# A change to a kernel

A Trainium2 kernel in Tile. Each change is traced through the code before it is run; then its result is given, and at the end why.

## The inputs

From the reference program:

~~~python
D_MODEL = 1024
BATCH = 1
SEQ = 512
DEPTH = 2
DEC_BATCH = 8
DEC_SEQ = 8
PAST_LEN = 4096
PAGE_SIZE = 128
N_AB = (DEPTH + 1) // 2
N_CD = DEPTH // 2
D_MIX = D_MODEL
EPS = 1e-6
GDN_HEADS = 4
GDN_DK = D_MODEL // 8
GDN_DV = D_MODEL // 8
GDN_CONV = 4
GDN_CHUNK = 64
D_A = GDN_HEADS * GDN_DV
D_QKV = GDN_HEADS * (2 * GDN_DK + GDN_DV)
SGU_CHUNK = 128
SGU_GROUPS = 4
D_B = D_MIX - D_A
SGU_GW = D_B // SGU_GROUPS
D_IN_AB = D_QKV + D_A + 2 * GDN_HEADS + 2 * D_B
AB_SPLITS = [D_QKV, D_QKV + D_A, D_QKV + D_A + GDN_HEADS, D_QKV + D_A + 2 * GDN_HEADS,
             D_QKV + D_A + 2 * GDN_HEADS + D_B]
POOL_WINDOWS = (2, 4, 8, 16)
POOL_GROUPS = len(POOL_WINDOWS)
D_C = D_MIX // 2
POOL_GW = D_C // POOL_GROUPS
POOL_BUF = max(POOL_WINDOWS) - 1
D_D = D_MIX - D_C
S5_GW = 16
S5_GROUPS = D_D // S5_GW
S5_STATE = 64
D_IN_CD = D_C + D_D
D_FF = 4 * D_MODEL
D_PLE = 256
kernel_name = 'hybrid_gdn_sgu_pool_s5_step'
_first_inputs = setup_inputs
~~~

The reference program's inputs, by name, type and shape:

~~~text
x_prompt: float32 [1, 512, 1024]
x_sample: float32 [8, 8, 1024]
state_conv: float32 [1, 8, 3, 1536]
state_delta: float32 [1, 8, 4, 128, 128]
state_pool: float32 [1, 8, 15, 512]
state_s5_re: float32 [1, 8, 32, 64]
state_s5_im: float32 [1, 8, 32, 64]
p_prompt: float32 [2, 1, 512, 256]
p_sample: float32 [2, 8, 8, 256]
norm_mix: float32 [2, 1024]
norm_ffn: float32 [2, 1024]
norm_pe: float32 [2, 1024]
norm_final: float32 [1024]
w_in_ab: float32 [1, 1024, 3080]
conv_qkv: float32 [1, 4, 1536]
a_log: float32 [1, 4]
dt_bias: float32 [1, 4]
norm_o: float32 [1, 128]
ln_v_gain: float32 [1, 512]
ln_v_bias: float32 [1, 512]
w_spatial: float32 [1, 4, 128, 128]
b_spatial: float32 [1, 4, 128]
w_out_ab: float32 [1, 1024, 1024]
w_in_cd: float32 [1, 1024, 1024]
w_pool: float32 [1, 4, 128, 128]
pool_scale: float32 [1, 512]
lam_re: float32 [1, 32, 64]
lam_im: float32 [1, 32, 64]
log_dt: float32 [1, 32]
b_re: float32 [1, 32, 64, 16]
b_im: float32 [1, 32, 64, 16]
c_re: float32 [1, 32, 16, 64]
c_im: float32 [1, 32, 16, 64]
d_skip: float32 [1, 512]
w_glu: float32 [1, 512, 512]
b_glu: float32 [1, 512]
w_out_cd: float32 [1, 1024, 1024]
w_ffn_up: float32 [2, 1024, 4096]
w_ffn_down: float32 [2, 4096, 1024]
w_pe_proj: float32 [2, 256, 1024]
w_pe_gate: float32 [2, 1024, 1024]
~~~

## The kernel

This version passes the check below. Parts that the changes do not touch are left out, as marked.

~~~python
import numpy as np
from contextlib import ExitStack, contextmanager, nullcontext
import concourse.bass as bass
import concourse.tile as tile
from concourse import mybir
F32 = mybir.dt.float32
F32R = mybir.dt.float32r
I32 = mybir.dt.int32
AF = mybir.ActivationFunctionType
ALU = mybir.AluOpType
PSUM = bass.MemoryType.PSUM
DRAM = bass.MemoryType.DRAM
MUL, ADD, SUB, MAX, MIN = ALU.mult, ALU.add, ALU.subtract, ALU.max, ALU.min
T = 576
HT = 288
KU = 4
NTS = [128, 603]
EPS = 1e-6
def last(gen):
    while True:
        try:
            next(gen)
        except StopIteration as e:
            return e.value
def f(ap):
    return ap.bitcast(F32)
def chain(*gens):
    for x in gens:
        yield from x
class Net:
    def __init__(self, tc, ctx, I, O):
        self.tc, self.nc, self.ctx, self.I, self.O = tc, tc.nc, ctx, I, O
        P = lambda name, bufs, **k: ctx.enter_context(tc.tile_pool(name=name, bufs=bufs, **k))
        self.keep = P("keep", 1)
        self.hp = P("hp", 10)
        self.xp = P("xp", 8)
        self.wp = P("wp", 3)
# ... lines 38 to 40 left out
        self.lo = nc.vector
        self.queue, self.share, self.ready = [], 1, []
        self.vec = self.keep.tile([128, I["vec"].shape[1]], F32, name="vec")
        self.ident = self.keep.tile([128, 128], F32, name="ident")
        self.ones = self.keep.tile([128, 128], F32, name="ones")
        self.epst = self.keep.tile([128, 1], F32, name="epst")
# ... lines 47 to 49 left out
    def banks(self, big, sm):
        pool = lambda n, b: self.tc.tile_pool(name=n, bufs=b, space=PSUM, reuse_waits="tile")
        with pool("sm", sm) as self.sm, pool("big", big) as self.big:
            yield
    def prime(self, ins=None):
        with self.tc.issue_after(ins.ins) if ins is not None else nullcontext():
            t = self.rp.tile([128, 1], F32, name="pr", tag="pr", bufs=1)
            self.nc.scalar.activation(t, self.epst, AF.Abs_reciprocal_sqrt)
    def unit(self, src, kt):
        if self.ready:
            return self.ready.pop(0)
        return self.split_unit(self.load_unit(src, kt))
    def load_unit(self, src, kt):
        raw = self.wp.tile([128, kt, 128], F32, name="wraw", tag="wraw", padded_shape=[128, KU, 128], bufs=4)
        self.last = self.nc.sync.dma_start(raw, src)
        self.flush(self.share)
        return raw
    def split_unit(self, raw):
        nc, kt = self.nc, raw.shape[1]
        ps = [128, KU, 128]
        hi = self.wp.tile([128, kt, 128], F32R, name="whi", tag="whi", padded_shape=ps)
        lo = self.wp.tile([128, kt, 128], F32R, name="wlo", tag="wlo", padded_shape=ps)
        nc.scalar.copy(hi, raw)
        self.lo.tensor_sub(lo, raw, f(hi))
        return hi, lo
    def later(self, out, src, axis, n):
        step = out.shape[axis] // n
        for k in range(n):
            s = (slice(None),) * axis + (slice(k * step, k * step + step),)
            self.queue.append((out[s], src[s]))
    def flush(self, n=None):
        for o, i in self.queue[:n]:
            self.late(o, i)
        del self.queue[:n]
    def late(self, out, src):
        with self.tc.issue_after(self.last.ins):
            return self.nc.sync.dma_start(out, src)
    def mm3(self, ps, hi, lo, x, start, stop, cs=(0, 1)):
        mm = self.nc.tensor.matmul
        xh, xl = x
        for c in cs:
            o = ps[:, c, 0:HT]
            s = slice(c * HT, (c + 1) * HT)
            mm(o, hi, xh[:, s], start=start, stop=False)
            mm(o, hi, xl[:, s], start=False, stop=False)
            self.pe_last = mm(o, lo, xh[:, s], start=False, stop=stop)
    def linear(self, src, xs, name="lin"):
        return last(self.pieces(src, xs, name))
    def pieces(self, src, xs, name="lin"):
        ps = self.big.tile([128, 2, 512], F32, name=name, tag="big")
        k, n = 0, len(xs)
        assert n == src.shape[1]
        for a in range(0, n, KU):
            kt = min(KU, n - a)
            hi, lo = self.unit(src[:, a:a + kt], kt)
            for j in range(kt):
                self.mm3(ps, hi[:, j, :], lo[:, j, :], xs[k], k == 0, k == n - 1)
                k += 1
            if k < n:
                yield
        return ps[:, :, 0:HT]
    def split(self, x, pool=None, tag="x"):
        pool = pool or self.xp
        hi = pool.tile([128, T], F32R, name=tag + "h", tag=tag + "h")
        lo = pool.tile([128, T], F32R, name=tag + "l", tag=tag + "l")
        self.nc.scalar.copy(hi, x)
        self.nc.vector.tensor_sub(lo, x, f(hi))
        return hi, lo
    def norm_begin(self):
        self.acc = None
        self.xs = []
    def norm_tile(self, h, g, square=True):
        nc = self.nc
        hi = self.xp.tile([128, T], F32R, name="xh", tag="xh")
        lo = self.xp.tile([128, T], F32R, name="xl", tag="xl")
        nc.scalar.activation(hi, h, AF.Copy, scale=g)
        nc.vector.scalar_tensor_tensor(lo, h, g, f(hi), op0=MUL, op1=SUB)
        self.xs.append((hi, lo))
        if square:
            self.square(h)
    def square(self, h):
        nc = self.nc
        if self.acc is None:
            self.acc = self.rp.tile([128, T], F32, name="acc", tag="acc", bufs=1)
            nc.scalar.square(self.acc, h)
        else:
            sq = self.tp.tile([128, T], F32, name="sq", tag="sq", bufs=2)
            nc.scalar.square(sq, h)
            nc.gpsimd.tensor_add(self.acc, self.acc, sq)
    def norm_end(self, *more):
        self._r, self._acc = None, [self.acc, *more]
        return self.xs
    @property
    def r(self):
        if self._r is None:
            with self.tc.high_priority():
                self._r = self.factor()
        return self._r
    @property
    def r3(self):
        return c3(self.r)
    def factor(self, n=1024):
        y = self.tp.tile([128, T], F32, name="ny", tag="nt", padded_shape=NTS)
        t = self.tp.tile([128, T], F32, name="nt", tag="nt", padded_shape=NTS)
        r = self.rp.tile([128, T], F32, name="r", tag="r", bufs=1)
        for c in range(2):
            self.half_factor(c, y, t, r, n)
        return r
    def half_factor(self, c, y, t, r, n=1024):
        nc = self.nc
        al = (0.5 / n) ** (1 / 3)
        s = slice(c * HT, (c + 1) * HT)
        ps = self.sm.tile([128, 512], F32, name="ss", tag="sm")
        pv = ps[:, 0:HT]
        for a in self._acc:
            mm = nc.tensor.matmul(pv, self.ones, a[:, s], start=a is self._acc[0], stop=a is self._acc[-1])
        est = nc.scalar.activation(y[:, s], pv, AF.Abs_reciprocal_sqrt, bias=self.epst, scale=1.0 / (n * al * al))
        nc.vector.scalar_tensor_tensor(t[:, s], y[:, s], -1.0, y[:, s], op0=MUL, op1=MUL)
        nc.vector.scalar_tensor_tensor(t[:, s], pv, n * EPS, t[:, s], op0=ADD, op1=MUL)
        nc.vector.scalar_tensor_tensor(r[:, s], t[:, s], 3.0 * n * al * al, y[:, s], op0=ADD, op1=MUL)
        return mm, est
    def t2(self, name="t", tag=None, bufs=None):
        return self.tp.tile([128, T], F32, name=name, tag=tag or name, bufs=bufs)
def c3(t):
    return t.rearrange("p (c n) -> p c n", c=2)
def ffn(N, h, xs, up, down, after, psrc, step=lambda: None):
    nc, tc = N.nc, N.tc
    with tc.tile_pool(name="hid", bufs=16, reuse_waits="tile") as hp, \
            tc.tile_pool(name="ft", bufs=2, reuse_waits="tile") as ft:
        for half in range(2):
            hid = []
            for m in range(16):
                ps = N.linear(up[half * 16 + m], xs, "up")
                a = ft.tile([128, T], F32, name="fa", tag="fa")
                nc.vector.tensor_mul(c3(a), ps, N.r3)
                s = ft.tile([128, T], F32, name="fs", tag="fs")
                nc.vector.scalar_tensor_tensor(s, a, 0.0, a, op0=MAX, op1=MUL)
                hid.append(N.split(s, hp, "hid"))
                if half and m == 0:
                    p = load_p(N, psrc)
                step()
            if half:
                N.norm_begin()
            for m in range(8):
                ps = N.linear(down[m][:, half * 16:half * 16 + 16], hid, "down")
                nc.vector.tensor_add(c3(h[m]), c3(h[m]), ps)
                if half:
                    after(m)
                step()
    return p
def load_p(N, src):
    p = [N.hp.tile([128, T], F32, name="p0", tag="h"), N.tp.tile([128, T], F32, name="p1", tag="nt", padded_shape=NTS)]
    for k in range(2):
        N.late(p[k], src[:, k])
    return p
def pe(N, h, xs, gate, proj, p, after, perm=False, finish=None):
    nc, tc = N.nc, N.tc
    with tc.tile_pool(name="pet", bufs=2, reuse_waits="tile") as pt:
        p = [N.split(x, pt, "p") for x in p]
        def gated(m):
            ps = N.linear(gate[m], xs, "gate")
            g = pt.tile([128, T], F32, name="pg", tag="pg")
            nc.vector.tensor_mul(c3(g), ps, N.r3)
            a = nc.scalar.activation(g, g, AF.Sigmoid)
            if m == 7:
                N.prime(a)
            return g
        def product(m):
            pp = N.linear(proj[m], p, "proj")
            q = pt.tile([128, T], F32, name="pq", tag="pq")
            nc.scalar.copy(c3(q), pp)
            return q
        for m in range(6 if finish else 8):
            if m:
                q = product(m)
                g = gated(m)
            else:
                g = gated(m)
                q = product(m)
            nc.vector.tensor_mul(g, g, q)
            if perm:
                o = N.hp.tile([128, T], F32, name="h", tag="h")
                v = lambda a: a.rearrange("p (n j) -> p j n", j=8)
                nc.vector.tensor_add(o.rearrange("p (j n) -> p j n", j=8), v(h[m]), v(g))
                h[m] = o
            else:
                nc.vector.tensor_add(h[m], h[m], g)
            after(m)
        if not finish:
            return
        r, fin = N.r, N.tp.tile([128, T], F32, name="fin", tag="nt", padded_shape=NTS)
        gs = [gated(m) for m in (6, 7)]
        ws = [N.unit(proj[m], 2) for m in (6, 7)]
        pp = [N.big.tile([128, 2, 512], F32, name="proj", tag="big") for _ in ws]
        sq = [pt.tile([128, T], F32, name="pq", tag="pq") for _ in ws]
        y = N.tp.tile([128, T], F32, name="ny", tag="nt", padded_shape=NTS)
        t = N.tp.tile([128, T], F32, name="nt", tag="nt", padded_shape=NTS)
        out = pt.tile([128, 8, T], F32, name="out", tag="out", bufs=1)
        N.norm_end(*sq)
        for c in range(2):
            s = slice(c * HT, c * HT + HT)
            for i in range(2):
                for k in range(2):
                    N.mm3(pp[i], ws[i][0][:, k], ws[i][1][:, k], p[k], k == 0, k == 1, (c,))
            for i in range(2):
                nc.vector.tensor_mul(gs[i][:, s], gs[i][:, s], pp[i][:, c, 0:HT])
                nc.vector.tensor_add(h[6 + i][:, s], h[6 + i][:, s], gs[i][:, s])
                (nc.vector if i else nc.gpsimd).tensor_mul(sq[i][:, s], h[6 + i][:, s], h[6 + i][:, s])
            N.half_factor(c, y, t, fin)
            finish(out, s, fin)
# ... lines 260 to 281 left out
SAMPLE = 14
EARLY = 6
HELD = 2
UM = 1
RATE2 = (2, 2, 1, 1)
def rsqrt_small(N, pool, x, n, name, y=None):
    nc = N.nc
    sh = [128] + list(x.shape[1:])
    if y is None:
        y = pool.tile(sh, F32, name=name + "y", tag="rsy")[:x.shape[0]]
        t = pool.tile(sh, F32, name=name + "t", tag="rst")[:x.shape[0]]
    else:
        t = pool.tile(sh, F32, name=name + "t", tag="rst")[128 - x.shape[0]:]
# ... lines 295 to 300 left out
def bc(ap, n, axis):
    sh = list(ap.shape)
    v = ap.unsqueeze(axis)
    sh.insert(axis, n)
    return v.to_broadcast(sh)
def layer0(N, h, xs, I, O, V, after):
    nc, tc = N.nc, N.tc
    ident, ones = N.ident, N.ones
    def mm(*a, **k):
        N.pe_last = nc.tensor.matmul(*a, **k)
    tr = nc.tensor.transpose
    with ExitStack() as ctx:
        P = lambda name, bufs, **k: ctx.enter_context(tc.tile_pool(name=name, bufs=bufs, reuse_waits="tile", **k))
# ... lines 314 to 316 left out
        def bank(name):
            return N.sm.tile([128, 512], F32, name=name, tag="sm")
        cst = k1.tile([128, C0_N], F32, name="cst")
# ... lines 320 to 326 left out
        hist = k1.tile([128, 12, 8, 3], F32, name="hist")
        ab = k1.tile([128, 2, 4], F32, name="ab")
        cbuf = k1.tile([128, 12, 9, 3], F32, name="cbuf")
        wba_r = k1.tile([128, 8, 8], F32, name="wba_r")
# ... lines 331 to 333 left out
        vt = [wk.tile([128, 512], F32, name="vt", tag=n) for n in ("Lt", "Lt", "TT", "TT", "Pm")]
        wsp = wk.tile([128, 4, 128], F32, name="wsp", tag="Er")
        wsps = wk.tile([64, 4, 64], F32, name="wsps", tag="D1", padded_shape=[64, 4, 128])
        lnb = wk.tile([128, 2, 512], F32, name="lnb", tag="S0")
        bsp = wk.tile([128, 4, 192], F32, name="bsp", tag="S0", padded_shape=[128, 4, 256])
        first = [N.pieces(I["wA"][20 + m], xs, "zv") for m in range(2)]
        for g in first:
            next(g)
        for m in range(4):
            ps = last(first[m]) if m < 2 else N.linear(I["wA"][20 + m], xs, "zv")
            for o, i in (((cst, I["c0"]), (N.ident, I["ident"])), ((lnb, I["lnb"]),), ((wsp, I["wsp"]), (wsps, I["wsps"])), ((bsp, I["bsp"]),))[m]:
                N.late(o, i)
            t = N.hp.tile([128, T], F32, name="gv", tag="h")
            if m < 2:
                nc.scalar.copy(c3(t), ps)
                gv.append(t)
                continue
            for g in gv if m == 2 else ():
                nc.vector.tensor_mul(g, g, N.r)
                nc.scalar.activation(g, g, AF.Gelu_apprx_tanh)
            nc.vector.tensor_mul(c3(t), ps, N.r3)
            nc.scalar.activation(t, t, AF.Gelu_apprx_tanh)
            gv.append(t)
        nc.gpsimd.tensor_mul(wsp, wsp, bc(tri, 4, 1))
        nc.gpsimd.tensor_mul(wsps, wsps, bc(tris, 4, 1))
        mv = sml.tile([128, 5, 2], F32, name="mv", tag="mv")
        nc.vector.memset(mv[:, 4], 1.0)
        for c in range(5):
            n = 128 if c < 4 else 64
            pv = bank("pvt")
            for m in range(4):
                tr(pv[:n, m * 128:m * 128 + 128], gv[m][:, c * 128:c * 128 + n], ident)
            nc.scalar.copy(vt[c][:n], pv[:n])
            st = sml.tile([128, 6], F32, name="st", tag="st")
            nc.vector.bn_stats(st[:n], vt[c][:n])
            nc.vector.bn_aggr(mv[:n, c], st[:n])
        rv = sml.tile([128, 5], F32, name="rv", tag="rv")
# ... lines 371 to 373 left out
        for c in range(5):
            n = 128 if c < 4 else 64
            nc.vector.tensor_scalar(vt[c][:n], vt[c][:n], mv[:n, c, 0:1], rv[:n, c:c + 1], op0=SUB, op1=MUL)
            nc.gpsimd.tensor_mul(vt[c][:n], vt[c][:n], lnb[:n, 0])
            nc.gpsimd.tensor_add(vt[c][:n], vt[c][:n], lnb[:n, 1])
# ... lines 379 to 383 left out
        def u_tile(m):
            ps = yield from N.pieces(I["wA"][16 + m], xs, "zu")
            t = N.tp.tile([128, T], F32, name="zut", tag="nt", padded_shape=NTS)
            nc.vector.tensor_mul(c3(t), ps, N.r3)
            nc.scalar.activation(t, t, AF.Gelu_apprx_tanh)
            nc.gpsimd.tensor_mul(gu[m], gu[m], t)
            yield
        def mix(m):
            pm = bank("pm")
            for c in range(4):
                mm(pm[:, c * 128:c * 128 + 128], vt[c][:, m * 128:m * 128 + 128], wsp[:, m], start=True, stop=True)
            ps_ = bank("pms")
            mm(ps_[:, 0:64], vt[4][:64, m * 128:m * 128 + 128], wsps[:, m], start=True, stop=True)
            ob = k1.tile([128, T], F32, name=f"gu{m}")
            gu.append(ob)
            nc.vector.tensor_add(by4(ob[:, 0:512]), by4(pm), bc(bsp[:, m, 0:128], 4, 1))
            nc.vector.tensor_add(ob[:, 512:576], ps_[:, 0:64], bsp[:, m, 128:192])
        wba_h = k1.tile([128, 8, 8], F32R, name="wba_h")
        wba_l = k1.tile([128, 8, 8], F32R, name="wba_l")
        nc.scalar.copy(wba_h, wba_r)
        nc.vector.tensor_sub(wba_l, wba_r, f(wba_h))
        ps = N.big.tile([128, 2, 512], F32, name="zba", tag="big")
        for k in range(8):
            N.mm3(ps[:8], wba_h[:, k], wba_l[:, k], xs[k], k == 0, k == 7)
        z8 = N.tp.tile([8, T], F32, name="z8", tag="nt", padded_shape=[8, 603])
        nc.vector.tensor_mul(c3(z8), ps[:8, :, 0:HT], c3(N.r[:8]))
        zt = bank("zt")
        for c in range(5):
            w = 128 if c < 4 else 64
            tr(zt[:w, c * 8:c * 8 + 8], z8[:, c * 128:c * 128 + w], ident[:8, :8])
        zba = k1.tile([128, 5, 8], F32, name="zba_t")
# ... lines 415 to 418 left out
        beta = k1.tile(sh, F32, name="beta")
        g = k1.tile(sh, F32, name="g")
        m1 = k1.tile(sh, F32, name="m1")
        m2 = k1.tile(sh, F32, name="m2")
        ea = k1.tile([128, 4], F32, name="ea")
# ... lines 424 to 439 left out
        gc = k1.tile(sh, F32, name="gc")
        ngc = k1.tile(sh, F32, name="ngc")
        negc = k1.tile(sh, F32, name="negc")
        tails = k1.tile([64, 4], F32, name="tails")
# ... lines 444 to 448 left out
        dk = k1.tile([128, 4, 4], F32, name="dk")
        egl = k1.tile([128, 4, 4], F32, name="egl")
# ... lines 451 to 460 left out
        Ers = k1.tile([128, 4, 64], F32, name="Ers")
        D1s = k1.tile([64, 4, 64], F32, name="D1s")
# ... lines 463 to 467 left out
        Mk = k1.tile([128, 1088], F32, name="Mk")
        nc.gpsimd.memset(Mk, 0.0)
        def conv(m, out):
            ps = yield from N.pieces(I["wA"][m], xs, "qkv")
            E = N.tp.tile([128, 603], F32, name="E", tag="nt")
            Y = N.tp.tile([128, 600], F32, name="Y", tag="nt", padded_shape=NTS)
# ... lines 474 to 491 left out
        dstate = k1.tile([128, 4, 128], F32, name="dstate")
        blkc = lambda c: slice(c * 128, c * 128 + 128)
        t88 = lambda a: a.rearrange("p (b t) -> p b t", t=8)
        def project(e, i):
            m, n = ((4 + e, "k"), (e, "q"), (8 + e, "v"))[i]
            if e >= 2:
                o = N.hp.tile([128, T], F32, name=n + "f", tag="h")
            else:
                o = wk.tile([128, T], F32, name=n + "f", tag=n + "f")
            yield from conv(m, o)
            kqv[e].append(o)
            yield
        kqv = [[] for _ in range(4)]
        skq = k1.tile([128, 4, 2, 64], F32, name="skq")
        kts = k1.tile([64, 4, 128], F32, name="kts")
        vs = k1.tile([64, 4, 128], F32, name="vs")
        ws = k1.tile([128, 2, 4], F32, name="ws")
        def inv8(Ls, TTs, P, nb):
            n = len(Ls)
            ld = sml.tile([128, 8, 8], F32, name="ld", tag="ld")[:P]
            pl = bank("pl")
            d4 = [P, 4, 8, 8]
            for i, L in enumerate(Ls):
                l4 = ld[:, 4 * i:4 * i + 4]
                nc.vector.reduce_sum(l4, L.rearrange("p c (b i) -> p c i b", i=8), axis=mybir.AxisListType.X)
                X = L.rearrange("p c n -> p (c n)")[:, 0:256]
# ... lines 518 to 522 left out
            t8 = sml.tile([128, 8, 8], F32, name="t8", tag="t8")[:P, 0:4 * n]
            u8 = sml.tile([128, 8, 8], F32, name="u8", tag="u8")[:P, 0:4 * n]
# ... lines 525 to 534 left out
        def pair(e0, kqv):
            H = range(2)
            es = slice(e0, e0 + 2)
            big = lambda n, **k: [wk.tile([128, 4, 128], F32, name=n, tag=n, **k) for _ in H]
# ... lines 539 to 550 left out
            ss = sml.tile([128, 2, 2, 5], F32, name="ss", tag="ss")
            nc.gpsimd.memset(ss, 0.0)
            kt = big("kt")
            for i in H:
# ... lines 555 to 557 left out
                junk = wk.tile([128, 128], F32, name="junk", tag="junk")
# ... lines 559 to 581 left out
            w = sml.tile([128, 2, 5], F32, name="w", tag="w")
# ... lines 583 to 600 left out
            sa = sml.tile([128, 2, 5], F32, name="sa", tag="sa")
            cq = sml.tile([128, 2, 5], F32, name="cq", tag="cq")
            def scales():
                ra = rsqrt_small(N, sml, ss, 20, "ra")
                nc.vector.scalar_tensor_tensor(sa, ra[:, :, 0], -1.0, ss[:, :, 0], op0=MUL, op1=MUL)
                nc.vector.tensor_scalar(cq, ra[:, :, 1], -128.0 ** -0.5, None, op0=MUL)
# ... lines 607 to 660 left out
            so = sml.tile([128, 2, 4], F32, name="so", tag="so")
            S = [None, None]
            for c in range(4):
                for i in H:
                    pc = bank("pc")
                    rhs = va[i][:, c]
                    if c:
                        rhs = wk.tile([128, 128], F32, name="rhs", tag="rhs")
# ... lines 669 to 671 left out
                    u = wk.tile([128, 128], F32, name="u", tag="u")
# ... lines 673 to 675 left out
                    else:
                        Sn = wk.tile([128, 128], F32, name="S", tag="S", bufs=4)
# ... lines 678 to 687 left out
                    junk = wk.tile([128, 128], F32, name="junk", tag="junk")
# ... lines 689 to 700 left out
        def sample():
# ... lines 702 to 707 left out
            Ls = k1.tile([64, 4, 64], F32, name="Ls")
# ... lines 709 to 722 left out
            Tt = k1.tile([64, 4, 64], F32, name="Tt")
# ... lines 724 to 726 left out
            t_ = wk.tile([64, 4, 128], F32, name="ts", tag="ts", bufs=1)
# ... lines 728 to 738 left out
            junk = wk.tile([128, 128], F32, name="junk", tag="junk")
            sos = k1.tile([128, 4], F32, name="sos")
# ... lines 741 to 743 left out
            for e in range(4):
# ... lines 745 to 747 left out
                for a in range(2):
                    pss = bank("pss")
                    um = wk.tile([64, 4, 128], F32, name="um", tag="um")
# ... lines 751 to 760 left out
            ro = sml.tile([128, 4], F32, name="ros", tag="ros")
# ... lines 762 to 764 left out
        def load_S0(e):
            S0 = wk.tile([128, 8, 128], F32, name="S0", tag="S0")
            nc.sync.dma_start(S0, I["S0"][:, e])
            return S0
        ohs = k1.tile([128, 4, 128], F32, name="ohs")
        nc.gpsimd.memset(ohs, 0.0)
        outs = {}
        def load_h(m):
            h[m] = N.hp.tile([128, T], F32, name="h", tag="h")
            nc.scalar.dma_start(h[m], I["xT"][:, m])
        def out_a(m):
            load_h(m)
            ps = yield from part_a(m)
            nc.vector.tensor_add(c3(h[m]), c3(h[m]), ps)
            yield
        def part_a(m):
            return (yield from N.pieces(I["wout0"][m][:, 0:4], obs, "outa"))
        obs, held = [], []
        def ahead():
            obs.extend(N.split(t) for t in gu)
            for m in range(8 - EARLY, 8 - EARLY + HELD):
                held.append((yield from part_a(m)))
                yield
        def advance(gens, work, rate, until=None):
            n, live, gens = 0, [], list(gens)
            while until in live if until and n else gens or live:
                while gens and gens[0][0] <= n:
                    live.append(gens.pop(0)[1])
                for x in list(live):
                    if next(x, live) is live:
                        live.remove(x)
                with tc.issue_after(N.pe_last.ins):
                    for _ in range(rate[n] if n < len(rate) else 0):
                        next(work, None)
                n += 1
        def gate_tile(e):
            ps = yield from N.pieces(I["wA"][12 + e], xs, "zg")
            s = N.hp.tile([128, T], F32, name="sg", tag="h")
            nc.vector.tensor_mul(c3(s), ps, N.r3)
            a = nc.scalar.activation(s, s, AF.Silu)
            if e == 3:
                N.prime(a)
            sg.append(s)
            yield
        def head_out(e, oh):
            po = bank("pot")
            for c in range(4):
                tr(po[:, c * 128:c * 128 + 128], oh[:, c], ident)
            oa = N.tp.tile([128, T], F32, name="oa", tag="nt", padded_shape=NTS)
            hi = N.xp.tile([128, T], F32R, name="xh", tag="xh")
            lo = N.xp.tile([128, T], F32R, name="xl", tag="xl")
            oas.append((hi, lo))
            gated(e, po, oa, slice(0, 512))
        def gated(e, po, oa, s):
            hi, lo = oas[e]
            nc.vector.scalar_tensor_tensor(oa[:, s], po, V("norm_o"), sg[e][:, s], op0=MUL, op1=MUL)
            nc.scalar.copy(hi[:, s], oa[:, s])
            nc.vector.tensor_sub(lo[:, s], oa[:, s], f(hi[:, s]))
        def head_sample():
            oa = N.tp.tile([128, T], F32, name="oa", tag="nt", padded_shape=NTS)
            for e in range(4):
                po = bank("pos")
                tr(po[:, 0:128], ohs[:, e], ident)
                gated(e, po[:, 64:128], oa, slice(512, 576))
        for m in range(4):
            mix(m)
        N.lo = nc.gpsimd
        first, second = pair(0, kqv[0:2]), pair(2, kqv[2:4])
        def until_decay(x):
            while next(x) != "decay":
                pass
# ... lines 836 to 847 left out
        for k, ps in enumerate(held):
# ... lines 849 to 855 left out
        N.lo = nc.vector
# ... lines 857 to 867 left out
TWO_PI = 2 * np.pi
# ... lines 869 to 871 left out
MAGIC = float(1.5 * 2 ** 23)
LN1 = 0.693359375
LN2 = float(np.log(2) - 0.693359375)
POOLED = 0
SHARE = 1
ORDER0 = "d0 d1 d2 c3 i0 d3 i1 s0 i2 i3 s1 c2 c1 c0".split()
ORDER = "w3 y0 w2 y1 w1 y2 y3 w0 y4 y5 o0 y6 y7 o1 o2 o3 o4 o5 o6 o7".split()
WINS = (2, 4, 8, 16)
def consts1():
    t = np.arange(16)
    return np.stack([1.0 / np.minimum(w, t + 1) for w in WINS]).astype(np.float32)
def s5_scratch(pool):
    t = lambda n, s: pool.tile(s, F32, name=n)
    return dict(W1=t("dW1", [128, 16, 2, 128]), CL=t("dCL", [128, 32, 128]), Z=t("dZ", [16, 32, 15, 16]),
                Tp=t("dTp", [128, 32, 128]), tab=t("dtab", [128, 3, 16, 64]), U=t("dU", [512, T]), Y=t("dY", [512, T]),
                lam=t("dlam", [128, 2, 16]))
def s5_pre(N, pool, I, D):
    nc = N.nc
    gp = nc.gpsimd
    mm, tr = nc.tensor.matmul, nc.tensor.transpose
    def tl(name, shape=(128, 16), **k):
        return pool.tile(list(shape), F32, name=name, **k)
# ... lines 894 to 896 left out
    dt, zr, zi, kk, ex, rho, rho8, t2 = (tl(n) for n in ("s5dt", "s5zr", "s5zi", "s5kk", "s5ex", "s5rho", "s5rho8", "s5t2"))
    vec = nc.vector
    def horner(o, x, cs):
        vec.tensor_scalar(o, x, float(cs[-1]), None, op0=MUL)
        for c in cs[-2::-1]:
            vec.scalar_tensor_tensor(o, o, float(c), x, op0=ADD, op1=MUL)
    def rint(o, x, s):
        vec.tensor_scalar(o, x, s, None, op0=MUL)
        vec.tensor_scalar(o, o, MAGIC, None, op0=ADD)
        vec.tensor_scalar(o, o, -MAGIC, None, op0=ADD)
# ... lines 907 to 923 left out
    def dbl(o, x):
        vec.scalar_tensor_tensor(o, x, 2.0, x, op0=ADD, op1=MUL)
# ... lines 926 to 933 left out
    ph = tl("s5ph", (128, 2, 16))
# ... lines 935 to 956 left out
    def unit_norm(v):
        nc.vector.tensor_mul(ta, v[:, 0], v[:, 0])
        nc.vector.tensor_mul(tb, v[:, 1], v[:, 1])
        nc.vector.tensor_add(ta, ta, tb)
        nc.vector.tensor_scalar(ta, ta, -0.5, 1.5, op0=MUL, op1=ADD)
        nc.vector.tensor_mul(v, v, bc(ta, 2, 1))
    def sq(o, v):
        nc.vector.tensor_mul(ta, v[:, 0], v[:, 0])
        nc.vector.tensor_mul(tb, v[:, 1], v[:, 1])
        nc.vector.scalar_tensor_tensor(o[:, 1], v[:, 0], 2.0, v[:, 1], op0=MUL, op1=MUL)
        nc.vector.tensor_sub(o[:, 0], ta, tb)
# ... lines 968 to 997 left out
    u1 = tl("s5u1", (128, 16, 32))
# ... lines 999 to 1027 left out
    for q in range(4):
# ... lines 1029 to 1032 left out
        WB = tl("s5WB", (128, 2, 4, 16, 8))
        CL = tl("s5CL", (128, 2, 4, 16, 8))
        x, y = tl("s5x", (128, 4, 16)), tl("s5y", (128, 4, 16))
        b16 = lambda v: bc(v[:, ps4], 16, 2)
        def cmul(o, a, l, conj):
            gp.tensor_mul(x, a[0], b16(l[0]))
            gp.tensor_mul(y, a[1], b16(l[1]))
            (gp.tensor_add if conj else gp.tensor_sub)(o[0], x, y)
            gp.tensor_mul(x, a[0], b16(l[1]))
            gp.tensor_mul(y, a[1], b16(l[0]))
            if conj:
                gp.tensor_sub(o[1], y, x)
            else:
                gp.tensor_add(o[1], x, y)
# ... lines 1047 to 1068 left out
        pk = N.sm.tile([128, 512], F32, name="s5pk", tag="sm")
# ... lines 1070 to 1076 left out
        for s in range(2):
            pw1 = N.sm.tile([128, 512], F32, name="s5pw1", tag="sm")
# ... lines 1079 to 1098 left out
def layer1(N, h, xs, I, O, V, D, after):
    nc, tc = N.nc, N.tc
    mm, tr = nc.tensor.matmul, nc.tensor.transpose
    with ExitStack() as ctx:
        P = lambda name, bufs, **k: ctx.enter_context(tc.tile_pool(name=name, bufs=bufs, reuse_waits="tile", **k))
# ... lines 1104 to 1106 left out
        def bank(name):
            return N.sm.tile([128, 512], F32, name=name, tag="sm")
        W1 = wk.tile([128, 16, 2, 128], F32, name="W1", tag="b16")
        CL = wk.tile([128, 32, 128], F32, name="CL", tag="b16")
        tab = k1.tile([128, 3, 16, 64], F32, name="tab")
        cosn, sinn, rho = tab[:, 0], tab[:, 1], tab[:, 2]
        lam8 = k1.tile([128, 2, 16], F32, name="lam8")
        hist = k1.tile([128, 4, 8, 15], F32, name="phist")
        rc = k1.tile([128, 4, 16], F32, name="rc")
        pst = k1.tile([128, 4, 9, 15], F32, name="pst")
        s0 = k1.tile([128, 2, 16, 8], F32, name="s0")
        s0x = k1.tile([128, 32, 8], F32, name="s0x")
        so = k1.tile([128, 2, 16, 9], F32, name="so")
        S = k1.tile([128, 32, 72], F32, name="S")
        U = k1.tile([128, 32, 72], F32, name="U")
        N.late(hist, I["phist"])
        N.late(rc, I["c1"])
        N.share = 2
# ... lines 1125 to 1131 left out
        def xd(m):
            ps = N.linear(I["wcd"][4 + m], xs, "xd")
            u = N.tp.tile([128, T], F32, name="u", tag="nt", padded_shape=NTS)
            nc.vector.tensor_mul(c3(u), ps, N.r3)
            nc.scalar.dma_start(D["U"][128 * m:128 * m + 128], u)
            nc.scalar.dma_start(U[:, 8 * m:8 * m + 8], Ud[:, 8 * m:8 * m + 8])
        q4 = lambda name: wk.tile([128, 1024], F32, name=name, tag="q4", bufs=4, padded_shape=[128, 2 * T]).rearrange(
            "p (g n) -> p g n", n=64)
        R, t1, t2 = [q4("R0"), q4("R1")], q4("rt1"), q4("rt2")
        Vs = k1.tile([128, 2, 16, 8], F32, name="Vs")
# ... lines 1142 to 1180 left out
        def xc(m):
            ps = N.linear(I["wcd"][m], xs, "xc")
            X = wk.tile([128, 711], F32, name="X", tag="X", bufs=3)
# ... lines 1184 to 1193 left out
            nc.scalar.copy(pst[:, m, 0], X[:, 512:527])
            nc.scalar.copy(pst[:, m, 1:9], xs_[:, :, 8:23])
            a, k = X, 1
            while k < WINS[m]:
                b = wk.tile([128, 711], F32, name="Wsum", tag="X", bufs=3)
                lo = 2 * k - 1
                (nc.gpsimd if m >= POOLED else nc.vector).tensor_add(b[:, lo:711], a[:, lo:711], a[:, lo - k:711 - k])
                a, k = b, 2 * k
            mt = k1.tile([128, T], F32, name="mt", tag="mt", bufs=4)
            mv = mt.rearrange("p (j n) -> p j n", n=72)
            ap = a[:, 15:527].rearrange("p (n j) -> p j n", j=8)
            as_ = a[:, 527:711].rearrange("p (b t) -> p t b", t=23)[:, 15:23]
            nc.vector.scalar_tensor_tensor(mv[:, :, 0:64], ap, 1.0 / WINS[m], xp, op0=MUL, op1=SUB)
            nc.vector.scalar_tensor_tensor(mv[:, :, 64:72], as_, 1.0 / WINS[m], xs_.rearrange("p b t -> p t b")[:, 15:23], op0=MUL, op1=SUB)
            hd = wk.tile([128, 16], F32, name="hd", tag="hd")
            nc.vector.tensor_mul(hd, a[:, 15:31], rc[:, m])
            nc.vector.tensor_sub(mv[:, :, 0:2], hd.rearrange("p (n j) -> p j n", j=8), xp[:, :, 0:2])
            mts[m] = mt
        for x in ORDER0:
# ... lines 1213 to 1217 left out
            elif k == "i":
                inputs(m)
                if m == 1:
                    N.share = SHARE
                    nc.gpsimd.tensor_copy(S[:, :, 64:72], s0x)
                if m == 3:
                    Tp = wk.tile([128, 32, 128], F32, name="Tp", tag="b16")
                    N.later(Tp, D["Tp"], 1, 8)
                    N.share = 2
            else:
                with tc.high_priority():
                    scan(m)
        nc.scalar.dma_start(O["pool"], pst)
        def wpool(m):
            ms = N.split(mts[m])
            ps = N.linear(I["wpool"][:, m:m + 1], [ms], "wpool")
            hi = N.xp.tile([128, T], F32R, name="och", tag="xh")
            lo = N.xp.tile([128, T], F32R, name="ocl", tag="xl")
            sc = V("pool_scale")[:, m:m + 1]
            nc.scalar.activation(c3(hi), ps, AF.Copy, scale=sc)
            nc.vector.scalar_tensor_tensor(c3(lo), ps, sc, c3(f(hi)), op0=MUL, op1=SUB)
            ocs[m] = hi, lo
        def outc(m):
            ps = yield from N.pieces(I["wout1"][m][:, 0:4], ocs, "outc")
            adds.append(nc.vector.tensor_add(c3(h[m]), c3(h[m]), ps))
            yield
        Yd = D["Y"].rearrange("(g c) (i n) -> (c i) g n", c=16, n=72)
        adds, ys, yf, Yt = [], [], [], []
        def py(b):
            if b % 2 == 0:
                Yt.append(wk.tile([128, T], F32, name="Y", tag="q4", bufs=4, padded_shape=[128, 2 * T]))
            ps = bank("py")
            with tc.issue_after(N.pe_last.ins):
                for k in range(4):
                    g = 4 * b + k
                    o = ps[:, 72 * k:72 * k + 72]
                    mm(o, Tp[:, g], U[:, g], start=True, stop=False)
                    pe_last = mm(o, CL[:, g], S[:, g], start=False, stop=True)
            N.pe_last = pe_last
            nc.scalar.copy(Yt[-1][:, 288 * (b % 2):288 * (b % 2) + 288], ps[:, 0:288])
            if b % 2:
                m = b // 2
                nc.sync.dma_start(Yd[:, 8 * m:8 * m + 8], Yt[-1].rearrange("p (g n) -> p g n", n=72))
        N.flush()
        for x in ORDER:
            k = x[0]
            if k == "y":
                py(int(x[1]))
            else:
                with tc.issue_after(N.pe_last.ins):
                    wpool(int(x[1])) if k == "w" else last(outc(int(x[1])))
        for m in range(4):
            with tc.issue_after(adds[min(7, 2 * m + 2)].ins):
                y = N.tp.tile([128, T], F32, name="yl", tag="nt", padded_shape=NTS)
                nc.sync.dma_start(y, D["Y"][128 * m:128 * m + 128])
                u = k1.tile([128, T], F32, name="u_", tag="mt", bufs=4)
                nc.sync.dma_start(u, D["U"][128 * m:128 * m + 128])
                nc.vector.scalar_tensor_tensor(u, u, V("d_skip")[:, m:m + 1], y, op0=MUL, op1=ADD)
            nc.scalar.activation(u, u, AF.Gelu_apprx_tanh)
            yf.append(u)
            hl = wk.tile([128, 2, T], F32R, name="yhl", tag="q4", bufs=4)
            nc.scalar.copy(hl[:, 0], u)
            dve = nc.vector.tensor_sub(hl[:, 1], u, f(hl[:, 0]))
            ys.append((hl[:, 0], hl[:, 1]))
        ods = []
        for m in range(4):
            ps = N.linear(I["wglu"][m], ys, "glu")
            s = N.tp.tile([128, T], F32, name="gs", tag="nt", padded_shape=NTS)
            a = nc.scalar.activation(c3(s), ps, AF.Sigmoid, bias=V("b_glu")[:, m:m + 1])
            if m == 3:
                N.prime(a)
            nc.vector.tensor_mul(s, s, yf[m])
            ods.append(N.split(s))
        with tc.issue_after(dve.ins):
            x2 = k1.tile([128, 16, 8], F32, name="x2")
# ... lines 1293 to 1298 left out
            nc.scalar.dma_start(O["s5o"], so)
        N.norm_begin()
        for m in range(8):
            ps = N.linear(I["wout1"][m][:, 4:8], ods, "outd")
            nc.vector.tensor_add(c3(h[m]), c3(h[m]), ps)
            after(m)
def wt(a):
    K, M = a.shape
    return np.ascontiguousarray(a.reshape(K // 128, 128, M // 128, 128).transpose(2, 1, 0, 3))
def ft(a):
    return np.ascontiguousarray(a.T.reshape(-1, 128, a.shape[0]).transpose(1, 0, 2))
def vt(a):
    return a.reshape(-1, 128).T
VEC = [("norm_mix0", 8), ("norm_mix1", 8), ("norm_ffn0", 8), ("norm_ffn1", 8), ("norm_pe0", 8), ("norm_pe1", 8),
       ("norm_final", 8), ("conv", 48), ("norm_o", 1), ("pool_scale", 4), ("d_skip", 4), ("b_glu", 4)]
PERM = np.arange(576).reshape(72, 8).T.reshape(-1)
def rep(a):
    return np.broadcast_to(a[None], (128,) + a.shape)
def prep(i):
    i = {k: np.asarray(v) for k, v in i.items()}
    d = {}
    cat = lambda a, b: np.concatenate([a.reshape(-1, a.shape[-1]), b.reshape(-1, b.shape[-1])], 0)
    d["xT"] = ft(cat(i["x_prompt"], i["x_sample"]))
    p = [cat(i["p_prompt"][l], i["p_sample"][l]) for l in range(2)]
    d["p0"], d["p1"] = ft(p[0]), ft(p[1][PERM])
    conv = i["conv_qkv"][0].reshape(4, 12, 128).transpose(2, 1, 0).reshape(128, 48)
    v = {"conv": conv, "norm_final": vt(i["norm_final"]), "norm_o": vt(i["norm_o"][0])}
# ... lines 1326 to 1330 left out
    for n, w in VEC:
        assert v[n].shape == (128, w), n
    d["vec"] = np.concatenate([v[n] for n, _ in VEC], 1)
    d["ident"] = np.eye(128, dtype=np.float32)
# ... lines 1335 to 1339 left out
    for l in range(2):
        d[f"up{l}"], d[f"down{l}"] = wt(i["w_ffn_up"][l]), wt(i["w_ffn_down"][l])
        d[f"gate{l}"], d[f"proj{l}"] = wt(i["w_pe_gate"][l]), wt(i["w_pe_proj"][l])
    d["c0"] = consts0()
# ... lines 1344 to 1349 left out
    d["wsps"] = np.tile(ws[:8, :, :8], (8, 1, 8))
    b = i["b_spatial"][0]
    d["bsp"] = rep(np.concatenate([b, np.tile(b[:, :8], (1, 8))], 1))
# ... lines 1353 to 1355 left out
    d["c1"] = rep(consts1())
    pair = lambda a: a.reshape((16, 2, 64) + a.shape[2:]).transpose((1, 2, 0) + tuple(range(3, a.ndim + 1))).reshape((128, 16) + a.shape[2:])
    dt = np.broadcast_to(i["log_dt"][0][:, None], (32, 64))
    d["s5p"] = np.stack([pair(i["lam_re"][0]), pair(i["lam_im"][0]), pair(dt)], 1)
    d["s5b"] = np.stack([pair(i["b_re"][0]), pair(i["b_im"][0])], 1)
    d["s5c"] = np.stack([pair(i[k][0].transpose(0, 2, 1)) for k in ("c_re", "c_im")], 1)
    d["s5s0"] = np.stack([pair(i[k][0].transpose(1, 2, 0)) for k in ("state_s5_re", "state_s5_im")], 1)
    d["s5s0x"] = np.stack([i[k][0].transpose(2, 1, 0) for k in ("state_s5_re", "state_s5_im")]).reshape(128, 32, 8)
    return {k: np.ascontiguousarray(a) for k, a in d.items()}
OUTS = dict(y=(128, 8, T), sgv_p=(128, 512), sgv_s=(64, 512), conv=(128, 12, 9, 3), delta_p=(128, 4, 128),
            delta_s=(128, 4, 8, 128), pool=(128, 4, 9, 15), s5o=(128, 2, 16, 9))
POOLED_Y = (1, 3, 5)
def trunk(tc, I, O):
    with ExitStack() as ctx:
        N = Net(tc, ctx, I, O)
# ... lines 1371 to 1375 left out
        V = lambda n: N.vec[:, off[n][0]:off[n][0] + off[n][1]]
        col = lambda n, m: V(n)[:, m:m + 1]
        D = s5_scratch(ctx.enter_context(tc.tile_pool(name="dram", bufs=1, space=DRAM)))
        N.prime()
        nc.sync.dma_start(N.vec, I["vec"])
        h, raw = [], []
        for k in range(8):
            t = N.hp.tile([128, T], F32, name="h", tag="h")
            nc.sync.dma_start(t, I["xT"][:, k])
            h.append(t)
            if k % 2 == 0:
                a = k // KU * KU
                raw.append(N.load_unit(I["wA"][20 + k // 2 % 2][:, a:a + KU], KU))
        with N.banks(2, 4):
            N.norm_begin()
            acc = N.rp.tile([128, T], F32, name="acc2", tag="r", bufs=1)
            for k in range(8):
                N.norm_tile(h[k], col("norm_mix0", k), False)
                if k % 2 == 0:
                    N.ready.append(N.split_unit(raw[k // 2]))
                if k >= 3:
                    N.square(h[k - 3])
            N.square(h[5])
            for k in range(6, 8):
                sq = acc if k == 6 else N.tp.tile([128, T], F32, name="sq", tag="sq", bufs=2)
                nc.vector.tensor_mul(sq, h[k], h[k])
            nc.vector.tensor_add(acc, acc, sq)
            xs = N.norm_end(acc)
            layer0(N, h, xs, I, O, V, lambda m: N.norm_tile(h[m], col("norm_ffn0", m)))
        ctx.enter_context(N.banks(3, 2))
        xs = N.norm_end()
        with tc.tile_pool(name="s5pre", bufs=1, reuse_waits="tile") as pool:
            pre = s5_pre(N, pool, I, D)
            p = ffn(N, h, xs, I["up0"], I["down0"], lambda m: N.norm_tile(h[m], col("norm_pe0", m)), I["p0"],
                    lambda: (next(pre, None), next(pre, None)))
            for _ in pre:
                pass
        xs = N.norm_end()
        N.norm_begin()
        pe(N, h, xs, I["gate0"], I["proj0"], p, lambda m: N.norm_tile(h[m], col("norm_mix1", m)), True)
        xs = N.norm_end()
        layer1(N, h, xs, I, O, V, D, lambda m: N.norm_tile(h[m], col("norm_ffn1", m)))
        xs = N.norm_end()
        p = ffn(N, h, xs, I["up1"], I["down1"], lambda m: N.norm_tile(h[m], col("norm_pe1", m)), I["p1"])
        xs = N.norm_end()
        N.norm_begin()
        gain = lambda m: col("norm_final", m)
        def scaled(m):
            N.square(h[m])
            nc.scalar.activation(h[m], h[m], AF.Copy, scale=gain(m))
        def finish(out, s, r):
            for m in range(8):
                if m >= 6:
                    nc.vector.scalar_tensor_tensor(out[:, m, s], h[m][:, s], gain(m), r[:, s], op0=MUL, op1=MUL)
                else:
                    (nc.gpsimd if m in POOLED_Y else nc.vector).tensor_mul(out[:, m, s], h[m][:, s], r[:, s])
                if m % 2:
                    nc.sync.dma_start(O["y"][:, m - 1:m + 1, s], out[:, m - 1:m + 1, s])
        pe(N, h, xs, I["gate1"], I["proj1"], p, scaled, finish=finish)
def kernel(**inputs):
    import concourse.bacc as bacc
    from concourse.bass_utils import run_bass_kernel_spmd
    nc = bacc.Bacc("TRN2", target_bir_lowering=False, num_devices=1)
    arrays = prep(inputs)
    I = {k: nc.dram_tensor("in_" + k, a.shape, mybir.dt.from_np(a.dtype), kind="ExternalInput").ap() for k, a in arrays.items()}
    O = {k: nc.dram_tensor("out_" + k, s, F32, kind="ExternalOutput").ap() for k, s in OUTS.items()}
    with tile.TileContext(nc, schedule_with_timeline_sim=True) as tc:
        trunk(tc, I, O)
    r = run_bass_kernel_spmd(nc, [{"in_" + k: a for k, a in arrays.items()}], core_ids=[0]).results[0]
# ... lines 1445 to 1447 left out
    conv = r["conv"].transpose(2, 3, 1, 0).reshape(9, 3, 1536)
    pool = r["pool"].transpose(2, 3, 1, 0).reshape(9, 15, 512)
    s5 = r["s5o"].reshape(2, 64, 2, 16, 9).transpose(2, 4, 3, 0, 1).reshape(2, 9, 32, 64)
    out = (y[:512].reshape(1, 512, 1024), y[512:].reshape(8, 8, 1024),
           conv[None, :1], r["delta_p"].transpose(1, 0, 2)[None, None], r["sgv_p"][None, None], pool[None, :1],
           s5[0][None, :1], s5[1][None, :1],
           conv[None, 1:], r["delta_s"].transpose(2, 1, 0, 3)[None], r["sgv_s"].reshape(1, 8, 8, 512), pool[None, 1:],
           s5[0][None, 1:], s5[1][None, 1:])
    return tuple(np.ascontiguousarray(a) for a in out)
~~~

## The check

Each version is built for the chip and then run in the instruction-level simulator with its race detector on. The run must end, and the outputs must be finite and agree with the reference within bounds. A version can fail by a data race, a semaphore race, a deadlock, NaN or inf, wrong values, a read of memory that it has not written, or a refusal by the build. The simulator fills memory that was never written with NaN and refuses most reads of bytes that still belong to an earlier tile. Tile gives a tile its slot at its first write; tiles of one tag take their slots in the order in which the code first writes them, while other ready work may be reordered; a deadlock over slots is found when the kernel is built.

## Change 1, to the kernel above

~~~diff
--- before.py
+++ after.py
@@ -15,6 +15,7 @@
 HT = 288
 KU = 4
 NTS = [128, 603]
+QRAW, QSUM, PLAIN = 8, 4, 2
 EPS = 1e-6
 def last(gen):
     while True:
@@ -108,6 +109,45 @@
             if k < n:
                 yield
         return ps[:, :, 0:HT]
+    def quad_pools(self, pool):
+        self.qp = pool
+    def quad_units(self, s1, s2):
+        nc = self.nc
+        ps = [128, KU, 128]
+        n = s1.shape[1] // 2
+        raws = []
+        for s, a in ((s2, n), (s1, 0), (s2, 0), (s1, n)):
+            raw = self.qp.tile(ps, F32, name="qraw", tag="qraw", bufs=QRAW)
+            self.last = nc.sync.dma_start(raw, s[:, a:a + n])
+            self.flush(self.share)
+            raws.append(raw)
+        a22, a11, a21, a12 = raws
+        def add(a, b):
+            o = self.qp.tile(ps, F32, name="qsum", tag="qsum", bufs=QSUM)
+            nc.gpsimd.tensor_add(o, a, b)
+            return o
+        u1 = add(a21, a22)
+        u2 = add(u1, a11)
+        u3 = add(a11, a21)
+        u4 = add(u2, a12)
+        return a22, a11, u2, a12, u3, u1, u4
+    def quad(self, s1, s2, B):
+        al = self.big.tile([128, 2, 512], F32, name="qa", tag="big")
+        be = self.big.tile([128, 2, 512], F32, name="qb", tag="big")
+        X, Y, Z, V = al[:, 0, 0:HT], al[:, 1, 0:HT], be[:, 0, 0:HT], be[:, 1, 0:HT]
+        mm = self.nc.tensor.matmul
+        us = self.quad_units(s1, s2)
+        plan = ((V, 0, "t4", True, True), (X, 1, "b11", True, False), (Y, 2, "t2", True, False), (X, 3, "b21", False, True),
+                (Y, 4, "t3", False, True), (Z, 5, "t1", True, False), (Z, 6, "b22", False, True))
+        for o, i, b, first, end in plan:
+            hi, lo = self.split_unit(us[i])
+            n = len(B[b])
+            for k in range(n):
+                xh, xl = B[b][k]
+                mm(o, hi[:, k], xh, start=first and k == 0, stop=False, skip_group_check=True)
+                mm(o, hi[:, k], xl, start=False, stop=False, skip_group_check=True)
+                self.pe_last = mm(o, lo[:, k], xh, start=False, stop=k == n - 1, skip_group_check=True)
+            yield o
     def split(self, x, pool=None, tag="x"):
         pool = pool or self.xp
         hi = pool.tile([128, T], F32R, name=tag + "h", tag=tag + "h")
@@ -196,6 +236,85 @@
                 if half:
                     after(m)
                 step()
+    return p
+def ffn_quad(N, h, xs, up, down, after, psrc, gain):
+    nc, tc = N.nc, N.tc
+    with tc.tile_pool(name="qw", bufs=2, reuse_waits="tile") as qp, \
+            tc.tile_pool(name="qx", bufs=8, reuse_waits="tile") as qx, \
+            tc.tile_pool(name="hid", bufs=8, reuse_waits="tile") as hp, \
+            tc.tile_pool(name="ft", bufs=2, reuse_waits="tile") as ft:
+        N.quad_pools(qp)
+        lo, hi = slice(0, HT), slice(HT, T)
+        B = {n: [] for n in ("b11", "b21", "b22", "t1", "t2", "t3", "t4")}
+        def operands(k):
+            b = ft.tile([128, T], F32, name="qb", tag="fa")
+            nc.scalar.activation(b[:, lo], h[k][:, hi], AF.Copy, scale=gain(k))
+            nc.scalar.activation(b[:, hi], h[k + 4][:, hi], AF.Copy, scale=gain(k + 4))
+            p = ft.tile([128, T], F32, name="qt", tag="fs")
+            q = ft.tile([128, T], F32, name="qt", tag="fs")
+            stt = nc.vector.scalar_tensor_tensor
+            stt(p[:, lo], h[k][:, lo], gain(k), b[:, lo], op0=MUL, op1=SUB)
+            nc.vector.tensor_sub(p[:, hi], b[:, lo], b[:, hi])
+            nc.vector.tensor_add(q[:, lo], b[:, hi], p[:, lo])
+            stt(q[:, hi], h[k + 4][:, lo], gain(k + 4), q[:, lo], op0=MUL, op1=SUB)
+            ph, pl = N.split(p, qx, "qx")
+            qh, ql = N.split(q, qx, "qx")
+            cut = lambda t, s: (t[0][:, s], t[1][:, s])
+            for n, t, s in (("b11", xs[k], lo), ("b21", xs[k + 4], lo), ("b22", xs[k + 4], hi), ("t1", (ph, pl), lo),
+                            ("t3", (ph, pl), hi), ("t2", (qh, ql), lo), ("t4", (qh, ql), hi)):
+                B[n].append(cut(t, s))
+        def plain(m):
+            ps = N.linear(up[m], xs, "up")
+            a = ft.tile([128, T], F32, name="fa", tag="fa")
+            nc.vector.tensor_mul(c3(a), ps, N.r3)
+            s = ft.tile([128, T], F32, name="fs", tag="fs")
+            nc.vector.scalar_tensor_tensor(s, a, 0.0, a, op0=MAX, op1=MUL)
+            return N.split(s, hp, "hid")
+        def pair(m):
+            s = ft.tile([128, 2, HT], F32, name="qs", tag="qs")
+            a = ft.tile([128, T], F32, name="fa", tag="fa")
+            b = ft.tile([128, T], F32, name="fb", tag="fs")
+            g = N.quad(up[m], up[m + 1], B)
+            V, X = next(g), next(g)
+            nc.scalar.copy(s[:, 0], X)
+            Y = next(g)
+            nc.vector.tensor_sub(s[:, 1], s[:, 0], Y)
+            next(g)
+            nc.scalar.activation(a[:, lo], X, AF.Relu)
+            next(g)
+            nc.vector.tensor_sub(s[:, 0], s[:, 0], Y)
+            nc.vector.tensor_sub(b[:, lo], V, s[:, 0])
+            Z = next(g)
+            nc.vector.scalar_tensor_tensor(b[:, hi], Z, -1.0, s[:, 0], op0=MUL, op1=SUB)
+            nc.vector.scalar_tensor_tensor(b, b, 0.0, b, op0=MAX, op1=MUL)
+            nc.gpsimd.tensor_mul(b, b, r2)
+            next(g)
+            nc.vector.tensor_add(a[:, hi], Z, s[:, 1])
+            nc.scalar.activation(a[:, hi], a[:, hi], AF.Relu)
+            nc.scalar.square(a, a)
+            nc.gpsimd.tensor_mul(a, a, r2)
+            return [N.split(a, hp, "hid"), N.split(b, hp, "hid")]
+        for q in range(4):
+            hid = []
+            for j in range(4):
+                m = 8 * q + 2 * j
+                if q == 0 and j < PLAIN:
+                    hid += [plain(m), plain(m + 1)]
+                    if j == 0:
+                        r2 = N.hp.tile([128, T], F32, name="r2", tag="h")
+                        nc.gpsimd.tensor_mul(r2, N.r, N.r)
+                        for k in range(4):
+                            operands(k)
+                else:
+                    hid += pair(m)
+            if q == 3:
+                p = load_p(N, psrc)
+                N.norm_begin()
+            for m in range(8):
+                ps = N.linear(down[m][:, q * 8:q * 8 + 8], hid, "down")
+                nc.vector.tensor_add(c3(h[m]), c3(h[m]), ps)
+                if q == 3:
+                    after(m)
     return p
 def load_p(N, src):
     p = [N.hp.tile([128, T], F32, name="p0", tag="h"), N.tp.tile([128, T], F32, name="p1", tag="nt", padded_shape=NTS)]
@@ -1416,7 +1535,8 @@
         xs = N.norm_end()
         layer1(N, h, xs, I, O, V, D, lambda m: N.norm_tile(h[m], col("norm_ffn1", m)))
         xs = N.norm_end()
-        p = ffn(N, h, xs, I["up1"], I["down1"], lambda m: N.norm_tile(h[m], col("norm_pe1", m)), I["p1"])
+        p = ffn_quad(N, h, xs, I["up1"], I["down1"], lambda m: N.norm_tile(h[m], col("norm_pe1", m)), I["p1"],
+                     lambda m: col("norm_ffn1", m))
         xs = N.norm_end()
         N.norm_begin()
         gain = lambda m: col("norm_final", m)
~~~

### Trace

1. Hunks in order.
 - `QRAW, QSUM, PLAIN = 8, 4, 2`: two buffer counts and a number of plain trips.
 - `quad_pools`, `quad_units`: tags `qraw` (8) and `qsum` (4), four loads and four Pool adds per pair of output tiles.
 - `quad`: two tiles of tag `big`, four banks X, Y, Z, V, seven products.
 - `ffn_quad`: pools `qw`, `qx`, `hid` (8 instead of 16), `ft` (new tag `qs`), one extra `hp` tile `r2`, four quarters instead of two halves.
 - `trunk`: the second feed-forward block calls it with gain `norm_ffn1`.

2. Blocks. With n = 4 the loads are (s2, 4:8), (s1, 0:4), (s2, 0:4), (s1, 4:8), unpacked as `a22, a11, a21, a12`. Hence u1 = A21+A22, u2 = u1+A11, u3 = A11+A21, u4 = u2+A12. The return order `a22, a11, u2, a12, u3, u1, u4` matches plan indices 0 to 6.

3. Operands. B11 and B21 are the low columns of xs[k] and xs[k+4]; `b[:, lo]` is B12 and `b[:, hi]` is B22, with the same gain that `norm_tile` applied to the same h. Then p.lo = B11−B12 (t1), p.hi = B12−B22 (t3), q.lo = B22+B11−B12 (t2), q.hi = B21−t2 (t4). Each list receives k = 0..3, so n = 4.

4. Are the signs right, given that only sums of weights are used?
 - V = A22·(B21−t2). X first holds A11·B11, and s0 copies it. Y = u2·t2, s1 = X1−Y.
 - X then gains A12·B21: that is C11.
 - Y gains u3·t3; s0 = X1−u2t2−u3t3.
 - `b.lo = V − s0` = A22(B21−t2) − A11B11 + u2t2 + u3t3. The A22 terms leave B21. The A21 terms are t2+t3 = B11. The A11 terms are −B11+t2+t3 = 0. So it is C21.
 - Z = u1·t1, `b.hi` = −Z−s0. A22: −t1+t2 = B22−2t1 would be wrong if t1 were its own negative, so the expansion is needed: t2 = B22+t1, hence −t1+t2 = B22. A21: −t1+t2+t3 = B12. A11: zero. So it is C22.
 - Z gains u4·B22; `a.hi` = Z+s1. A22: t1+B22−t2 = 0; A21 the same; A11: B11+B22−t2 = B12; A12: B22. So it is C12.
 The algebra closes.

5. Generator count: two `next` calls for V and X, one for Y, one for X's second part, one for Y's second part, one for Z, one for Z's second part. That is seven, and each read stands between the right yields. X1 is copied before X grows; Z is read by `b[:, hi]` before u4 is added.

6. Does a start flag clear another open sum? `al` and `be` are [128, 2, 512] fp32, 2 KiB per middle index, so X, Y, Z and V each have their own bank. The Trainium skill (PSUM) says that a first matmul clears bits over its own bank only. Start is given once per bank at `first and k == 0`; later products have `start=False` and add. `stop` at each product's end has no effect on the bits. A synchronised read of a partial sum is allowed by that page; Tile orders the read against the next matmul by the tile's accesses.

7. PSUM slots: `banks(3, 2)` gives three `big` slots, six banks, and two `sm`. A pair takes two; the next pair's V takes the third and its X waits for a release. The earlier pair's readers need nothing from the later pair, so there is no cycle. First writes go `be` then `al`, and slots follow that order.

8. SBUF slots. `qsum`: four per pair. The next u1 needs one of them freed by its `split_unit`, which precedes it in code. On Pool the two multiplies by `r2` come before the next pair's adds. `qraw`: 8 is two pairs. `qx`: 4 trips of p and q fill 8 of 8 and no ninth is asked for. `hid`: 8 per quarter; the next quarter's writes wait for the `down` products, all earlier in code. `fa`, `fs`, `qs`: at most one, two and one live per body, with two buffers.

9. `hp` has 10: eight h, `r2`, and `p0` from `load_p` at q = 3, which is exactly ten. `r2` is written at q = 0, j = 0, before j = 2 first calls `pair`, so every read finds it written. `N.r` is formed in `plain(0)`, before `norm_begin` at q = 3 replaces `acc`; later pairs read only `r2`.

10. Activation: plain gives max(v,0)·v with v = ps·r. Pair gives max(b,0)·b·r² and relu(a)²·r², the same value. Both halves of a, b, s, p and q are written before any whole-tile read.

11. Order of `hid`: m and m+1 = a (C11, C12) and b (C21, C22), tiles 8q..8q+7, against `down[m][:, q*8:q*8+8]`. The last pair is up[30], up[31]. `after(m)` runs at q = 3 only, when `xs` has had its last read, so its eight `xh`/`xl` slots can be reused.

12. Legality: every VectorE operation has at most one PSUM input. The Trainium skill (PSUM) bars GpSimd from it; Pool touches only raw weights, a, b, `r` and `r2`. Moving operands are F32R from `split` or `norm_tile`, 288 columns, under the 512 limit.

13. Space per partition for the block: 8·2048 + 4·2048 + 16·2304 + 16·2304 + 6·2304 = 112128 bytes, against 82944 before. Visible outer pools: `hp` 23040, `xp` 36864, `wp` 20480, `r` and `acc` 4608, `sq` 4608, constants about 1.5 KB, plus `nt` at 2412 per buffer. With three `nt` buffers it is near 210.5 KB against about 212,800 bytes, so it is tight. The `tp` and `rp` buffer counts are left out (Net's lines 38 to 40), so the total cannot be formed, and no refusal follows from printed lines.

14. Precision: the extra sums are fp32 and each operand is split into high and low parts after summing. The error grows by a small factor, not to reduced-precision size.

15. Forecast: no fault follows from the printed lines. The riskiest new access is the mid-sum read of X, Y and Z, closed by separate banks and by each read being traced before the matmul that adds to that bank. What remains open is SBUF room, which rests on unseen buffer counts. The version is expected to pass.

Verdict before the run: it passes the check (chance of passing: 77 in 100).

### Result

The version passed the check. It also gave the right result on a Trainium2 chip.

## Why change 1 passed

A near version deadlocked:

~~~text
DeadlockException: Deadlock detected!
Tile qxh_11759 (needed by I-11761, InstTensorCopy from kernel.py::155) is waiting for a slot of tag 'qxh' (without tag= or offset=, a tile's tag is its name) of pool 'qw' (bufs=2); all of that tag's slots are held by qxh_11742, qxh_11746.
Tile wraw_12370 (needed by I-12371, InstDMACopy from kernel.py::65) is waiting for a slot of tag 'wraw' (without tag= or offset=, a tile's tag is its name) of pool 'wp' (bufs=4); all of that tag's slots are held by wraw_12246, wraw_12276, wraw_12308, wraw_12338.
[cut]
~~~

From that version to this one:

~~~diff
--- before.py
+++ after.py
@@ -241,4 +241,5 @@
     nc, tc = N.nc, N.tc
     with tc.tile_pool(name="qw", bufs=2, reuse_waits="tile") as qp, \
+            tc.tile_pool(name="qx", bufs=8, reuse_waits="tile") as qx, \
             tc.tile_pool(name="hid", bufs=8, reuse_waits="tile") as hp, \
             tc.tile_pool(name="ft", bufs=2, reuse_waits="tile") as ft:
@@ -257,6 +258,6 @@
             nc.vector.tensor_add(q[:, lo], b[:, hi], p[:, lo])
             stt(q[:, hi], h[k + 4][:, lo], gain(k + 4), q[:, lo], op0=MUL, op1=SUB)
-            ph, pl = N.split(p, qp, "qx")
-            qh, ql = N.split(q, qp, "qx")
+            ph, pl = N.split(p, qx, "qx")
+            qh, ql = N.split(q, qx, "qx")
             cut = lambda t, s: (t[0][:, s], t[1][:, s])
             for n, t, s in (("b11", xs[k], lo), ("b21", xs[k + 4], lo), ("b22", xs[k + 4], hi), ("t1", (ph, pl), lo),
@@ -271,5 +272,5 @@
             return N.split(s, hp, "hid")
         def pair(m):
-            s = ft.tile([128, 3, HT], F32, name="qs", tag="qs")
+            s = ft.tile([128, 2, HT], F32, name="qs", tag="qs")
             a = ft.tile([128, T], F32, name="fa", tag="fa")
             b = ft.tile([128, T], F32, name="fb", tag="fs")
@@ -282,8 +283,8 @@
             nc.scalar.activation(a[:, lo], X, AF.Relu)
             next(g)
-            nc.vector.tensor_sub(s[:, 2], s[:, 0], Y)
-            nc.vector.tensor_sub(b[:, lo], V, s[:, 2])
+            nc.vector.tensor_sub(s[:, 0], s[:, 0], Y)
+            nc.vector.tensor_sub(b[:, lo], V, s[:, 0])
             Z = next(g)
-            nc.vector.scalar_tensor_tensor(b[:, hi], Z, -1.0, s[:, 2], op0=MUL, op1=SUB)
+            nc.vector.scalar_tensor_tensor(b[:, hi], Z, -1.0, s[:, 0], op0=MUL, op1=SUB)
             nc.vector.scalar_tensor_tensor(b, b, 0.0, b, op0=MAX, op1=MUL)
             nc.gpsimd.tensor_mul(b, b, r2)
@@ -301,5 +302,5 @@
                     hid += [plain(m), plain(m + 1)]
                     if j == 0:
-                        r2 = ft.tile([128, T], F32, name="r2", tag="r2", bufs=1)
+                        r2 = N.hp.tile([128, T], F32, name="r2", tag="h")
                         nc.gpsimd.tensor_mul(r2, N.r, N.r)
                         for k in range(4):
~~~

The place most likely to break is the lifetime of the t operands. `operands(k)` runs for k = 0..3 before the first `pair`, and each trip calls `N.split` twice, so `qxh` and `qxl` each get 8 tiles. Their readers are the matmuls of `quad`, first traced at m = 4, and every later pair reads all 8 again. All must therefore be resident together. `tc.tile_pool(name="qx", bufs=8, ...)` gives exactly that.

The near version split into `qp`, pool `qw` with bufs=2. The message names the tag: `qxh_11759` waits while `qxh_11742` and `qxh_11746` hold both slots. Likely the holders are `ph` and `qh` of k = 0 and the waiter is `ph` of k = 1, at `nc.scalar.copy(hi, x)`. Slot `qh` of k = 0 is read by t4 and again by t2. Every later pair reads it again, and those pairs wait for `big` slots of the first pair, whose k = 1..3 matmuls need the tiles still waiting, so nothing frees. The `wraw` line is likely a consequence; the message is cut.

The deciding rule, that a tag's slot is reusable only after its tile's last use (for these operands, the last reader), fits the message and the code. The near version never became a program. The passing version also gave the right result on the chip.

The trace in hindsight. Step 8 decided it: "4 trips of p and q fill 8 of 8", with 8 `qxh` and 8 `qxl` tiles, though step 15 ranked the mid-sum PSUM read as riskier.

Step 12 is false: "Pool touches only raw weights, a, b, `r` and `r2`". `add` also writes `qsum` tiles and reads u1 and u2, and `after(m)` reaches the Pool add of `acc` and `sq`; all are SBUF, so the conclusion stands.

Step 4 writes "−t1+t2 = B22−2t1"; the value is B22, as that step then says.

Step 13's 112128 and 82944 bytes recount correctly. Its total near 210.5 KB assumes three `nt` buffers, which rests on left-out lines; the run settles that the space suffices.

To carry over. When a change prepares operands in a loop before the first code that consumes them, count the tiles of each tag alive until their last reader and compare that with the tag's `bufs` (the tile's own `bufs=` where given, else the pool's).
